# A change to a kernel

A Trainium2 kernel in raw Bass. Each change is traced through the code before it is run; then its result is given, and at the end why.

## The inputs

From the reference program:

~~~python
D_MODEL = 1024
BATCH = 1
SEQ = 256
DEPTH = 1
CHUNK = 64
Q_BLOCK = 128
HEAD_DIM = 64
D_MIX = D_MODEL
SB_HEADS = 8
SB_WIDTH = SB_HEADS * HEAD_DIM
RW_WIDTH = D_MIX - SB_WIDTH
RW_HEADS = RW_WIDTH // HEAD_DIM
DECAY_LORA = 64
AAA_LORA = 64
GATE_LORA = 128
RW_PROJ = 3 * RW_WIDTH + DECAY_LORA + AAA_LORA + GATE_LORA
PROJ_WIDTH = 3 * SB_WIDTH + RW_PROJ
D_FF = 2816
FFN_HALF = 0.5
RMS_EPS = 1e-6
LNX_EPS = 64e-5
GRID_W = 64
CTX_LEN = 256
EPS = 1e-6
N_HEADS = 8
HEAD_DIM_2 = D_MODEL // 16
QK_W = N_HEADS * 2 * HEAD_DIM_2
V_W = N_HEADS * 2 * HEAD_DIM_2
ATTN_SCALE = HEAD_DIM_2 ** -0.5
ROT_FREQS = HEAD_DIM_2 // 4
ROPE_BASE = 10000.0
LAMBDA_STD = 0.1
F_GROUPS = 4
F_GROUP_DIM = D_MODEL // 8
F_W = F_GROUPS * F_GROUP_DIM
Q_OFF = 0
K_OFF = Q_OFF + QK_W
V_OFF = K_OFF + QK_W
F_OFF = V_OFF + V_W
GA_OFF = F_OFF + F_W
GF_OFF = GA_OFF + D_MODEL
PROJ_W = GF_OFF + D_MODEL
N_GROUPS = 4
EXPERTS_PER_GROUP = 4
N_EXPERTS = N_GROUPS * EXPERTS_PER_GROUP
def setup_inputs(seed=0):
    out = dict(first_inputs(seed))
    for name, value in second_inputs(seed + 1).items():
        if name != "x":
            out[name + "_2"] = value
    return out
def setup_inputs(seed=0):
    import zlib
    import numpy as np
    out = dict(_drawn_inputs(seed))
    spreads = {}
    factors = {'sb_q_norm': 3.624,
     'sb_k_norm': 3.914,
     'rw_w2': 5.597,
     'rw_a0': 3.681,
     'rw_k_k': 4.615,
     'rw_k_a': 3.308,
     'rw_ln_w': 3.91,
     'rw_ln_b': 8.0,
     'norm_ffn2': 3.319,
     'b_mod_2': 3.524,
     'norm1_g_2': 8.0,
     'norm2_g_2': 6.545,
     'lam_q1_2': 64.0,
     'lam_k1_2': 64.0,
     'lam_q2_2': 5.192,
     'lam_k2_2': 4.702,
     'subln_g_2': 8.0,
     'b_router_group_2': 8.0,
     'b_router_expert_2': 8.0,
     'final_g_2': 8.106}
    for name, (base, spread) in spreads.items():
        noise = np.random.default_rng([zlib.crc32(name.encode()), seed]).standard_normal(out[name].shape)
        drawn = base * np.exp(spread * noise) if base else spread * noise
        out[name] = __import__('jax').numpy.asarray(drawn.astype(out[name].dtype))
    for name, factor in factors.items():
        out[name] = (out[name] * factor).astype(out[name].dtype)
    return out
~~~

## The kernel

This version passes the check below. Parts that the changes do not touch are left out, as marked.

~~~python
from contextlib import ExitStack
import numpy as np
import concourse.bass as bass
from concourse import mybir
P = 128
F32 = mybir.dt.float32
F32R = mybir.dt.float32r
U32 = mybir.dt.uint32
ACT = mybir.ActivationFunctionType
ALU = mybir.AluOpType
AX_X = mybir.AxisListType.X
T = 256
TT = T // P
D = 1024
KT = D // P
# ... lines 16 to 18 left out
CH = 64
# ... lines 20 to 23 left out
EPS = 1e-6
LNX_EPS = 64e-5
DECAY = float(np.exp(-0.5))
# ... lines 27 to 29 left out
HI_RING = 3
CONSTS = {}
def _columns(name, n, _at=[0]):
# ... lines 33 to 39 stand in the diff
def constant_table():
    c = np.zeros((P, N_CONST), np.float64)
    def put(name, a):
        at, n = CONSTS[name]
        c[:, at:at + n] = np.asarray(a).reshape(P, n)
    i = np.arange(P)
    put("ident", np.eye(P))
# ... lines 47 to 56 left out
    put("eps", np.tile([EPS, LNX_EPS], (P, 1)))
# ... lines 58 to 64 left out
    ang = (pos * inv[within % 16][:, None]).astype(np.float32).astype(np.float64)
    put("cos", np.cos(ang))
    put("sin", np.where((within % 32 < 16)[:, None], -np.sin(ang), np.sin(ang)))
    k = np.outer(i, i) % P
    put("dft_d", np.concatenate([np.cos(2 * np.pi * k / P), np.sin(2 * np.pi * k / P)], 1) / np.sqrt(T * P))
    kn = 2 * np.pi * (np.outer(tok, tok) % T) / T
    dn = np.stack([np.cos(kn), -np.sin(kn)], 1).reshape(TT, P, 2, T)
# ... lines 72 to 77 stand in the diff
    return c.astype(np.float32)
VECS = [("norm_ffn1", 8), ("norm_mix", 8), ("norm_ffn2", 8), ("norm1_g_2", 8), ("norm2_g_2", 8),
        ("sb_q_norm", 1), ("sb_k_norm", 1), ("sb_out_norm", 4), ("rw_mu", 14), ("rw_w0", 4), ("rw_a0", 4),
# ... lines 81 to 84 left out
for _n, _w in VECS:
# ... lines 86 to 90 left out
for _n, _w in ROWS:
# ... lines 92 to 112 left out
MATRICES = ["x", "ffn1_gate", "ffn1_up", "ffn1_down", "w_in", "rw_w2", "rw_a2", "rw_g2", "w_out", "ffn2_gate",
            "ffn2_up", "ffn2_down", "ctx_2", "w_mod_2", "w_in_2", "w_attn_out_2", "w_four_out_2", "w_out_2",
            "w_router_group_2", "w_router_expert_2", "w_exp_gate_2", "w_exp_up_2", "w_exp_down_2"]
def build(nc, a, out):
    ctx = ExitStack()
    with ctx:
        shared = {
            "act_mix": [("tanh_w", 1), ("sig_g", 1), ("sig_w", 4), ("sig_a", 4), ("decays", 3), ("w_end", 1),
                        ("kk_sq", 1), ("g_copied", 2), ("kk_norm", 1), ("q_sq", 1), ("q_root", 1), ("k_sq", 1),
# ... lines 122 to 140 stand in the diff
                                  ("scaled", 2, ("n1", "n2", "n3", "ctx", "n4", "n5")),
                                  ("turned", 4, ("n1", "n2", "n3", "ctx", "n4", "n5")),
                                  ("cols_a", 4, ("ctx", "n4", "n5")),
                                  ("cols_v", 4, ("ctx", "n4", "n5")),
# ... lines 145 to 149 left out
        for group, events in shared.items():
# ... lines 151 to 154 left out
        def S(name):
            group = base.get(name, (name, 0))[0]
            if group not in sems:
                sems[group] = ctx.enter_context(nc.semaphore(group))
            return sems[group]
        def W(name, n):
            before = base.get(name, (name, 0))[1]
            return S(name), n + before if before else n
        def sb(name, shape):
            return ctx.enter_context(nc.sbuf_tensor(name, shape, F32))
# ... lines 165 to 169 left out
        cst, cst_r = with_r("cst", [P, N_CONST])
        vec = sb("vec", [P, N_VEC])
        x = sb("x", [P, TT, D])
        hall, hall_r = with_r("hall", [P, 2, KT, T])
        gb, gb_r = with_r("gb", [P, 2, D])
        arena, arena_r = with_r("arena", [P, 27 * 1024])
        modc = sb("modc", [P, 48])
        small = sb("small", [P, 72])
        c_pad = sb("c_pad", [P, KT, 32])
        ps = ctx.enter_context(nc.psum_tensor("ps", [P, 8, 512], F32))
        def C(name):
            at, n = CONSTS[name]
            return cst[:, at:at + n]
# ... lines 183 to 185 left out
        def A(blk, n=1024, off=0):
            return arena[:, blk * 1024 + off:blk * 1024 + off + n]
# ... lines 188 to 191 left out
        ident, ones, head_mean = C("ident"), C("ones"), C("head_mean")
# ... lines 193 to 196 left out
        def rows(n):
# ... lines 198 to 208 left out
        def hi(n):
            if N_GATES <= n < N_FO:
                if (n - N_GATES) % 2:
                    past = CONSTS["causal"][0] + P
# ... lines 213 to 247 left out
        N_FO = N_WIN2 + 22
        N_AO = N_FO + 2
# ... lines 250 to 269 left out
        xn = A(25, 2048).rearrange("p (t n) -> p t n", t=TT)
# ... lines 271 to 300 left out
        ssum, rstd = small[:, 16:18], small[:, 18:20]
# ... lines 302 to 317 left out
        heads_sq, heads_rms = hall[:, 0], hall[:, 1]
        dft_mid = A(25, 2048).rearrange("p (t g n) -> p t g n", t=TT, g=4)
        four_hi, four_lo = (AR(j).rearrange("p (k n) -> p k n", k=4) for j in (13, 14))
        heads_hi, heads_lo, y_mix_hi, y_mix_lo = (AR(j, 2048).rearrange("p (k n) -> p k n", k=8)
                                                  for j in (23, 25, 2, 4))
# ... lines 323 to 340 stand in the diff
        gate_row = nc.dram_tensor("gate_row", (1, 2, D), F32, kind="Internal").ap()
        block = ctx.enter_context(nc.Block())
        w_four = a["w_four_out_2"].rearrange("(k p) n -> p k n", p=P)
# ... lines 344 to 350 left out
        def _(sp):
            def load(n, src, it=None, per=0):
                if n >= RING:
                    sp.wait_ge(*W("w_used", at(n - RING + 1, it, per)))
                view = slot(n).rearrange("p (k n) -> p k n", k=src.shape[1])
                sp.dma_start(view, src).then_inc(S(f"w_in_slot{n % RING}"), 16)
# ... lines 357 to 374 left out
            for t in range(TT):
                sp.dma_start(x[:, t, :], a["x"][t * P:(t + 1) * P, :]).then_inc(S(f"x_in{t}"), 16)
# ... lines 377 to 387 left out
                load(N_WIN2 + j, c256("w_in_2", c))
            for c in range(2):
# ... lines 390 to 395 stand in the diff
                def load_expert(m, src):
                    if first and m < RING:
                        sp.wait_ge(*W("w_used", N_EXP + m - RING + 1))
                    elif first:
                        if m == RING:
                            sp.wait_ge(*W("y_mix_lo", 4))
                            sp.wait_ge(*W("w_used", N_EXP))
                    else:
                        sp.wait_ge(*W("w_used", it * PAIR + (N_EXP + m - PAIR + 1)))
                    sp.dma_start(exp_slot(m).rearrange("p (k n) -> p k n", k=src.shape[1]), src).then_inc(
# ... lines 406 to 417 left out
            sp.wait_ge(*W("rounds", 1))
            n_r = sp.value_load(n_rounds[0:1, 0:1].bitcast(U32), min_val=1, max_val=4)
            with sp.Fori(E // 2 - 1, n_r * (E // 2)) as i:
                expert_pair((i % (E // 2)) * 2, i)
            sp.wait_ge(*W("final", 2))
# ... lines 423 to 426 left out
        def _(pool):
# ... lines 428 to 438 left out
            for j in range(5, 10):
                pool.wait_ge(*W("win_hi", j + 1))
                pool.tensor_tensor(lo_cols(N_WIN + j), cols(N_WIN + j), win_hi(j), ALU.subtract).then_inc(
# ... lines 442 to 444 left out
            for m in (inv_t, inv_tt):
                pool.tensor_copy(m, C("eye_st").unsqueeze(1).broadcast_to([P, 16, CH])).then_inc(S("inv_init"), 1)
            pool.wait_ge(*W("sb_expo", 4))
            for level in range(6):
                for t in range(TT):
# ... lines 450 to 453 left out
                    pool.tensor_tensor(level_a[level % 2][:, s8, :], ab_t[:, s8, :],
                                       C("levels")[:, level * CH:(level + 1) * CH].unsqueeze(1).broadcast_to(
# ... lines 456 to 459 left out
            pool.wait_ge(*W("gate_bias", 64))
            for j in range(4):
# ... lines 462 to 468 stand in the diff
        @block.tensor
        def _(pe):
# ... lines 471 to 474 left out
            def mm(out_, lhsT, rhs, start=True, stop=True, group=False):
                return pe.matmul(out_, lhsT, rhs, start=start, stop=stop, skip_group_check=group)
            def norm_transposes(tag, b0=0, src=None):
                for t in range(TT):
                    pe.wait_ge(*W(tag + "_scaled", t + 1))
                    for k in range(KT):
                        m = pe.transpose(ps[:, b0 + k // 2, (k % 2) * T + t * P:(k % 2) * T + (t + 1) * P],
                                         (xn if src is None else src)[:, t, k * P:(k + 1) * P], ident)
                        if t == TT - 1 and k % 2:
                            m.then_inc(S(tag + "_turned"), 1)
            def normed(tag):
                pe.wait_ge(*W(tag + "_cols_v", 4))
                pe.wait_ge(*W(tag + "_cols_a", 4))
# ... lines 488 to 492 left out
            def ffn(n0, tag):
                def half(n, bank, it, first=False):
# ... lines 495 to 548 left out
            def mod_part(i):
# ... lines 550 to 557 left out
                at_ = 256 * (vec_ % 2)
# ... lines 559 to 890 left out
            def values(h):
# ... lines 892 to 924 left out
            dft_n = C("dft_n").rearrange("p (t c n) -> p t c n", t=TT, c=2)
# ... lines 926 to 933 left out
            for c in range(2):
# ... lines 935 to 941 left out
                m.then_inc(S("w_used"), 1)
            for c in range(4):
# ... lines 944 to 952 left out
                m.then_inc(S("w_used"), 1)
            for c in range(4):
# ... lines 955 to 957 left out
                for f, t in last_first(c == 3, range(2)):
                    for h in range(2):
                        m = mm3(ps[:, 2 * t + h, :],
                                [y[:, 2 * c + f, t * P:(t + 1) * P] for y in (y_mix_hi, y_mix_lo)],
                                [w[:, f, h * 512:(h + 1) * 512] for w in (hi_rows(n), lo_rows(n))],
# ... lines 963 to 991 stand in the diff
                pe.wait_ge(*W("pick_t", i + 1))
                for t in range(TT):
                    for h in range(2):
                        m = mm(ps[:, 4 + 2 * t + h, :], pick_t[:, t, :], y_e[:, h * 512:(h + 1) * 512], start=False,
                               stop=False, group=True)
                    if sem:
                        m.then_inc(S(sem), 1)
# ... lines 999 to 1006 stand in the diff
                        m = mm(ps[:, 2 + k // 4, (k % 4) * P:(k % 4 + 1) * P], xn[:, t, k * P:(k + 1) * P],
                               pick[:, t, :], start=t == 0, stop=t == 1)
# ... lines 1009 to 1020 stand in the diff
                        for k in range(4):
                            for e in range(2):
                                m = mm(ps[e * SLOTS:(e + 1) * SLOTS, w, :],
                                       h_sel[:, 4 * c + k, e * SLOTS:(e + 1) * SLOTS], two[e][:, k, :],
                                       start=c == 0 and k == 0, stop=c == 1 and k == 3, group=True)
                                if k == 3:
                                    m.then_inc(S("w_used"), 1)
# ... lines 1028 to 1041 left out
                pe.wait_ge(*W("h_sel_v", i * 4 + 8))
                pe.wait_ge(*W("h_sel_a", i * 4 + 8))
# ... lines 1044 to 1062 left out
        def _(act):
            def f(out_, in_, func, **kw):
                return act.activation(out_, in_, func, **kw)
            def fetch(func):
                f(small[:, 70:71], EPS_COL, func)
            def norm(tag):
                for t in range(TT):
                    if tag == "n1":
                        act.wait_ge(*W(f"x_in{t}", 16))
                    else:
                        act.wait_ge(*W(norm_after[tag], 2 * (t + 1)))
                    f(xn[:, t, :], x[:, t, :], ACT.Square, accum_out=ssum[:, t:t + 1]).then_inc(S(tag + "_ss"), 1)
                    act.wait_ge(*W(tag + "_ss", t + 1))
                    f(rstd[:, t:t + 1], ssum[:, t:t + 1], ACT.Sqrt, scale=1.0 / D, bias=EPS_COL).then_inc(
                        S(tag + "_root"), 1)
            def norm_cols(tag, gain, shift=None, b0=0, c=1):
                for k in range(4, 8):
                    act.wait_ge(*W(tag + "_turned", k // 2 + 1))
                    f(hall[:, c, k, :], ps[:, b0 + k // 2, (k % 2) * T:(k % 2 + 1) * T], ACT.Identity,
                      scale=gain(k), bias=shift(k) if shift else 0.0).then_inc(S(tag + "_cols_a"), 1)
            def norm_cols_hi(tag, gain):
                for k in range(KT):
                    act.wait_ge(*W(tag + "_turned", k // 2 + 1))
                    f(h_hi[:, k, :], ps[:, 4 + k // 2, (k % 2) * T:(k % 2 + 1) * T], ACT.Copy,
                      scale=gain(k)).then_inc(S(tag + "_hi"), 1)
# ... lines 1088 to 1164 left out
            for k in range(4):
                act.wait_ge(*W("lora_w", k // 2 + 1))
                f(sig_w[:, k, :], ps[:, 4 + k // 2, (k % 2) * T:(k % 2 + 1) * T], ACT.Sigmoid,
                  bias=V("rw_w0", k)).then_inc(S("sig_w"), 1)
            for k in range(4):
                act.wait_ge(*W("lora_a", k // 2 + 1))
                f(av[:, k, :], ps[:, 6 + k // 2, (k % 2) * T:(k % 2 + 1) * T], ACT.Sigmoid,
                  bias=V("rw_a0", k)).then_inc(S("sig_a"), 1)
# ... lines 1173 to 1303 left out
            for t in range(TT):
# ... lines 1305 to 1307 left out
                f(small[:, 24 + t:25 + t], small[:, 22 + t:23 + t], ACT.Sqrt, scale=1.0 / D,
                  bias=EPS_COL).then_inc(S("ctx_root"), 1)
            def mod(j, k):
                return modc[:, 8 * j + k:8 * j + k + 1]
            def ctx_columns():
                act.wait_ge(*W("mod_cols", 3))
                act.wait_ge(*W("ctx_turned", 4))
                for k in range(4, 8):
                    f(ctx_h[:, k, :], ps[:, 4 + k // 2, (k % 2) * T:(k % 2 + 1) * T], ACT.Identity,
                      scale=mod(5, k), bias=mod(4, k)).then_inc(S("ctx_cols_a"), 1)
# ... lines 1318 to 1357 left out
            def attend(h):
                for t in range(TT):
# ... lines 1360 to 1363 left out
                    for i in range(2):
                        f(probs[n % 4][:, i, :], ps[:, 4 + 2 * t + i, :], ACT.Exp, scale=HD ** -0.5,
                          bias=small[:, 28 + 2 * t + i:29 + 2 * t + i],
                          accum_out=small[:, 36 + 2 * (n % 4) + i:37 + 2 * (n % 4) + i]).then_inc(S("att_p"), 1)
            def keep_head(h):
                act.wait_ge(*W("att_o", h + 1))
                f(heads[:, h, :], ps[:, 1, 0:T], ACT.Copy).then_inc(S("heads_kept"), 1)
            def square_heads(first, last):
                act.wait_ge(*W("heads_kept", last))
                f(heads_sq[:, first:last, :], heads[:, first:last, :], ACT.Square).then_inc(S("heads_sq"), 1)
            attend(0)
            act.wait_ge(*W("lam_sum", 1))
            f(small[:, 32:34], ps[:, 1, 0:2], ACT.Exp).then_inc(S("lam_exp"), 1)
            keep_product(13)
            for h in range(8):
# ... lines 1379 to 1386 left out
                for t in range(TT):
                    act.wait_ge(*W("att_turned", 2 * h + t + 1))
                    if h >= 2 and t == 0:
                        act.wait_ge(*W("att_o", h - 1))
                    f(att_t[h % 2][:, :, t * P:(t + 1) * P], ps[:, 2 + t, :].rearrange("p (k n) -> p k n", k=4),
                      ACT.Copy).then_inc(S("att_t"), 1)
            keep_product(21)
# ... lines 1394 to 1405 stand in the diff
                for g in range(2):
                    act.wait_ge(*W("dft_1", 2 * t + g + 1))
                    f(dft_mid[:, t, 2 * g:2 * g + 2, :], halves(2 * t + g), ACT.Copy).then_inc(S("dft_mid"), 1)
            for j in range(4):
                act.wait_ge(*W("heads_ss", j + 1))
                f(heads_rms[:, 2 * j:2 * j + 2, :], halves(4 + j), ACT.Sqrt, scale=1.0 / P,
                  bias=EPS_COL).then_inc(S("heads_root"), 1)
            for g in range(2):
                act.wait_ge(*W("dft_2", g + 1))
                if g == 0:
                    act.wait_ge(*W("dft_mid", 4))
                f(four_t[:, 2 * g:2 * g + 2, :], halves(g), ACT.Copy).then_inc(S("four_t"), 1)
                act.wait_ge(*W("four_t", g + 1))
                f(four_hi[:, 2 * g:2 * g + 2, :], four_t[:, 2 * g:2 * g + 2, :], ACT.Copy).then_inc(S("four_hi"), 1)
# ... lines 1420 to 1423 left out
            for n in range(N_AO, N_O2):
                split(n)
                if n == N_AO:
                    for j in range(2):
                        s4 = slice(4 * j, 4 * j + 4)
                        act.wait_ge(*W("heads_normed", j + 1))
                        f(heads_hi[:, s4, :], heads[:, s4, :], ACT.Copy).then_inc(S("heads_hi"), 1)
            for c in range(4):
                s2 = slice(2 * c, 2 * c + 2)
                split(N_O2 + c)
# ... lines 1434 to 1446 stand in the diff
            n_r = act.value_load(n_rounds[0:1, 0:1].bitcast(U32), min_val=1, max_val=4)
            def select():
                for k in range(4, 8):
                    f(h_sel[:, k, :], ps[:, 3, (k - 4) * P:(k - 3) * P], ACT.Identity, scale=mod(3, k),
                      bias=mod(2, k)).then_inc(S("h_sel_a"), 1)
            act.wait_ge(*W("gathered", 3))
            select()
            with act.Fori(0, n_r * (E // 2)) as i:
                act.wait_ge(*W("w_used", i * 12 + (N_EXP + 4)))
                f(by_twos(hs, "f p"), by_twos(ps[:, 0, :], "p f"), ACT.Silu).then_inc(S("hs_silu"), 1)
                act.wait_ge(*W("w_used", i * 12 + (N_EXP + 8)))
                act.wait_ge(*W("gathered", i * 2 + 5))
                select()
                act.wait_ge(*W("hs_turned", i + 1))
                f(hs_t, ps[:, 0, :].rearrange("p (k n) -> p k n", k=4), ACT.Copy).then_inc(S("hs_t"), 1)
                act.wait_ge(*W("w_used", i * 12 + (N_EXP + 12)))
                f(y_e[:, 0:512], ps[:, 2, :], ACT.Copy).then_inc(S("y_kept_a"), 1)
            fetch(ACT.Sqrt)
            for t in range(TT):
                act.wait_ge(*W("x5_done", 2 * (t + 1)))
                f(gated[:, t, :], x[:, t, :], ACT.Square, accum_out=ssum[:, t:t + 1]).then_inc(S("n6_ss"), 1)
                act.wait_ge(*W("n6_ss", t + 1))
                f(rstd[:, t:t + 1], ssum[:, t:t + 1], ACT.Sqrt, scale=1.0 / D, bias=EPS_COL).then_inc(
                    S("n6_root"), 1)
        @block.vector
        def _(v):
            steps = [0]
            def link(ins):
                steps[0] += 1
                ins.then_inc(S("v_step"), 1)
                v.wait_ge(*W("v_step", steps[0]))
            stt, ts, tt = v.scalar_tensor_tensor, v.tensor_scalar, v.tensor_tensor
            def norm_rows(tag):
                for t in range(TT):
                    v.wait_ge(*W(tag + "_root", t + 1))
                    link(v.reciprocal(rstd[:, t:t + 1], rstd[:, t:t + 1]))
                    o, src = xn[:, t, :], x[:, t, :]
                    if tag == "n5":
                        o = o.rearrange("q (c k p) -> q c k p", c=2, k=4)
                        src = src.rearrange("q (c p k) -> q c k p", c=2, k=4)
                    ts(o, src, rstd[:, t:t + 1], None, ALU.mult).then_inc(S(tag + "_scaled"), 1)
# ... lines 1488 to 1495 left out
            def norm_cols(tag, gain, shift=None, b0=0, c=1):
                for k in range(4):
                    v.wait_ge(*W(tag + "_turned", k // 2 + 1))
                    src = ps[:, b0 + k // 2, (k % 2) * T:(k % 2 + 1) * T]
                    o = hall[:, c, k, :]
                    if shift:
                        m = ts(o, src, gain(k), shift(k), ALU.mult, ALU.add)
                    else:
                        m = ts(o, src, gain(k), None, ALU.mult)
                    m.then_inc(S(tag + "_cols_v"), 1)
# ... lines 1506 to 1508 left out
                    v.wait_ge(*(W("w_used", used) if t else W("tile_0", tile_0_of[tag])))
# ... lines 1510 to 1547 left out
            def mod_columns():
                for q, r, j, gain in ((0, 0, 0, None), (0, 1, 4, None), (1, 0, 1, "norm1_g_2"),
# ... lines 1550 to 1552 left out
                    if q < 2:
                        turned = ps[:, 0, q * 256:(q + 1) * 256].rearrange(
# ... lines 1555 to 1557 left out
                    else:
                        for h in range(2):
                            half_ = slice(h * HD, (h + 1) * HD)
                            turned = ps[half_, 1, 16 * (q - 2):16 * (q - 1)].rearrange(
# ... lines 1562 to 1750 left out
            def mod(j, k):
                return modc[:, 8 * j + k:8 * j + k + 1]
# ... lines 1753 to 1842 left out
            for j in range(2):
# ... lines 1844 to 1847 left out
                stt(ho, ho, small[:, 44:45], heads_rms[:, s4, :], ALU.mult, ALU.mult).then_inc(S("heads_normed"), 1)
# ... lines 1849 to 1851 left out
                tt(heads_lo[:, s4, :], ho, heads_hi[:, s4, :], ALU.subtract).then_inc(S("heads_lo"), 1)
            v.wait_ge(*W("gates_sig", 2))
            for c in range(2):
                v.wait_ge(*W("w_used", N_FO + c + 1))
# ... lines 1856 to 1859 left out
            for c in range(4):
                s2 = slice(2 * c, 2 * c + 2)
                if c == 0:
                    split(N_AO + 3)
                v.wait_ge(*W("w_used", N_AO + c + 1))
                link(tt(ga[:, s2, :], ga[:, s2, :], ps[:, 4 + c, :].rearrange("p (f n) -> p f n", f=2), ALU.mult))
                tt(y_mix[:, s2, :], y_mix[:, s2, :], ga[:, s2, :], ALU.add).then_inc(S("y_mix"), 1)
                split(N_O2 + c)
                v.wait_ge(*W("y_mix_hi", c + 1))
# ... lines 1869 to 1874 stand in the diff
                                W("tile_0", 4)))
                    for h in range(2):
                        s = slice(h * 512, (h + 1) * 512)
# ... lines 1878 to 1885 stand in the diff
            b16 = lambda m: m.unsqueeze(2).broadcast_to([P, TT, 16])
# ... lines 1887 to 1946 stand in the diff
                        p_ = pos_tab[:, bass.ds(i * 4 + (2 * e + t), 1)]
                        m = ts(pick[:, t, e * SLOTS:(e + 1) * SLOTS], C("iota"), p_, None, ALU.is_equal)
                m.then_inc(S("picked"), 1)
            def build_pick_g(i):
                for t in range(TT):
                    for e in range(2):
                        p_ = pos_tab[:, bass.ds(i * 4 + (2 * e + t), 1)]
                        g_ = gate_tab[:, bass.ds(i * 4 + (2 * e + t), 1)]
                        m = ts(pick_g[:, t, e * SLOTS:(e + 1) * SLOTS], C("iota"), p_, g_, ALU.is_equal, ALU.mult)
                m.then_inc(S("picked_g"), 1)
            def select():
                for k in range(4):
# ... lines 1959 to 1976 stand in the diff
                build_pick_g(i + 1)
                v.wait_ge(*W("w_used", i * 12 + (N_EXP + 12)))
                v.tensor_copy(y_e[:, 512:1024], ps[:, 3, :]).then_inc(S("y_kept_v"), 1)
            add_gated("x5_done", 1, 4)
            v.wait_ge(*W("final_gain", 1))
            for t in range(TT):
                v.wait_ge(*W("n6_root", t + 1))
                link(v.reciprocal(rstd[:, t:t + 1], rstd[:, t:t + 1]))
                stt(xn[:, t, :].rearrange("p (b n) -> p b n", b=2), x[:, t, :].rearrange("p (b n) -> p b n", b=2),
                    rstd[:, t:t + 1], ps[:, 0:2, :], ALU.mult, ALU.mult).then_inc(S("final"), 1)
# ... lines 1987 to 2000 left out
~~~

## The check

Each version is built for the chip and then run in the instruction-level simulator with its race detector on. The run must end, and the outputs must be finite and agree with the reference within bounds. A version can fail by a data race, a semaphore race, a deadlock, NaN or inf, wrong values, a read of memory that it has not written, or a refusal by the build. The simulator fills memory that was never written with NaN and refuses most reads of bytes that still belong to an earlier tile. The race detector takes semaphore waits and drains, with what follows from them, as order. Queue order serves between TensorE's matmuls and transposes, except in the row-tile case below; on another engine it does not order a compute instruction's write after an earlier compute instruction's read, whatever the distance. It also counts as data races, when nothing orders them, two engines on one PSUM bank and 32-partition quadrant, reads included; two matmuls from different row tiles of one tiling mode into one bank and quadrant; and two Pool instructions in which different Q7 cores both read or both write the same 16 partitions, the cores being counted from each operand's start partition. A wait on an engine's compute instruction covers its earlier compute instructions. Most reads of SBUF or PSUM bytes last written under another tensor's name are refused, padding included.

## Change 1, to the kernel above

~~~diff
--- before.py
+++ after.py
@@ -33,7 +33,7 @@
     CONSTS[name] = (_at[0], n)
     _at[0] += n
     return _at[0]
-for _n, _w in (("ident", 128), ("eps", 2), ("ones", 128), ("dft_d", 256), ("dft_n", 1024), ("iota", 64), ("rev", 16), ("half", 2), ("neg_half", 2),
+for _n, _w in (("ident", 128), ("eps", 2), ("ones", 128), ("dft_d", 256), ("dft_n", 1024), ("iota", 64), ("rev", 16), ("fold", 32), ("half", 2), ("neg_half", 2),
                ("causal", 384), ("head_mean", 128), ("neg_tri", 128), ("neg_ones", 128), ("causal_add", 384),
                ("levels", 6 * 64), ("strict", 64), ("incl", 64), ("cos", 256), ("sin", 256), ("eye_st", 64)):
     N_CONST = _columns(_n, _w)
@@ -72,6 +72,7 @@
     put("dft_n", dn.transpose(1, 0, 2, 3))
     half = (i[:, None] // CH == np.arange(2)[None, :]) * 1.0
     put("half", half)
+    put("fold", i[:, None] % 32 == np.arange(32)[None, :])
     put("neg_half", -half)
     put("iota", np.tile(np.arange(64), (P, 1)))
     put("rev", np.tile(16 - np.arange(16), (P, 1)))
@@ -122,19 +123,20 @@
                         ("b_tok", 2), ("k_root", 1), ("k_tok", 2)],
             "act_rms": [("sbo_sq", 2), ("sbo_root", 1), ("y_sq", 2), ("y_root", 1)],
             "act_tail": [("dft_mid", 4), ("gates_sig", 2), ("heads_hi", 2), ("y_mix_hi", 4),
-                         ("route_exp", 2)],
+                         ("route_c0", 1), ("route_exp", 2)],
             "pe_mix": [("lora_w", 2), ("lora_a", 2), ("lora_g", 2), ("kk_ms", 2), ("bonus_sum", 2),
                        ("q_ms", 2), ("v_turned", 2), ("b_turned", 2), ("k_ms", 2), ("k_turned", 2),
                        ("gram_b", 4), ("gram_k", 4)],
             "pe_rms": [("sbo_ms", 2), ("y_mean", 2), ("y_var", 2)],
-            "pe_tail": [("dft_1", 4), ("heads_ss", 4), ("dft_2", 2), ("logits", 1), ("places", 1), ("moe_sum", 2),
+            "pe_tail": [("dft_1", 4), ("heads_ss", 4), ("dft_2", 2), ("route_bias", 1), ("logits_t", 2), ("logits", 1), ("places", 2), ("moe_sum", 2),
                         ("final_gain", 1)],
                         "dve_mix": [("cum", 2), ("kk_raw", 4), ("bonus_prod", 1), ("kk_unit", 1), ("b_bar", 1), ("k_bar", 1),
                         ("arz", 4), ("bonus_v", 1), ("q_ready", 1), ("v_tok", 4), ("kn", 1), ("gram_b_masked", 8),
                         ("gram_k_masked", 8)],
             "dve_out": [("sb_out", 4), ("y_centred", 2), ("rw_out", 1)],
             "dve_tail": [("lam_prod", 1), ("head_gain", 1), ("y_four", 2), ("y_mix", 4),
-                         ("route_max", 1), ("route_diff", 1), ("chosen", 1), ("tables", 10), ("rounds", 1)],
+                         ("route_w", 1), ("route_shift", 1), ("n5_inv", 2),
+                         ("route_max", 1), ("chosen", 1), ("route_diff", 1), ("tables", 10), ("rounds", 1)],
         }
         for what, count, tags in (("ss", 2, ("n1", "n2", "n3", "ctx", "n4", "n5", "n6")),
                                   ("root", 2, ("n1", "n2", "n3", "ctx", "n4", "n5", "n6")),
@@ -323,18 +325,24 @@
         y_mix = A(4, 2048).rearrange("p (k n) -> p k n", k=8)
         gated = A(6, 2048).rearrange("p (t n) -> p t n", t=TT)
         SLOTS = 64
-        w_route, row_f = A(9, 160).rearrange("p (k n) -> p k n", k=KT), A(9, 1044, 160)[0:1, :]
+        past = CONSTS["causal"][0] + P
+        row_f, zero_blk = cst[0:1, past:past + 1044], cst[:, past + 1044:past + 1172]
+        w_route = cst[:, past + 1172:past + 1332].rearrange("p (k n) -> p k n", k=KT)
+        logits_t = cst[:, past + 1332:past + 1588]
+        w_gain = c_pad
+        w_shift, shift_sum = A(9, 160).rearrange("p (k n) -> p k n", k=KT), A(9, 20, 160)
+        logit_bias, logit = A(9, 20, 192), A(9, 64, 224).rearrange("p (t n) -> p t n", t=TT)
+        x4_t = hall[:, 1]
         h_sel = A(0).rearrange("p (k n) -> p k n", k=KT)
         hs, hs_t = A(1, 512), A(1, 512, 512).rearrange("p (k n) -> p k n", k=4)
         def by_twos(m, order):
             return m.rearrange(f"q (c {order}) -> q c f p", c=2, f=2)
-        y_e = A(2)
+        y_e = A(10)
         pick, pick_g = (A(3, 256, j).rearrange("p (t n) -> p t n", t=TT) for j in (0, 256))
-        pick_t = A(3, 256, 512).rearrange("p (t n) -> p t n", t=TT)
+        pick_t = cst[:, past + 1588:past + 1844].rearrange("p (t n) -> p t n", t=TT)
         pos_tab, gate_tab = A(4, 136), A(4, 136, 136)
         n_rounds = A(4, 1, 272)
         rt = lambda j, n=32: A(8, n, 32 * j)
-        zero_blk = A(7, 128)
         EPS_COL, LNX_COL = C("eps")[:, 0:1], C("eps")[:, 1:2]
         def banks(b0):
             return ps[:, b0:b0 + 2, :].rearrange("p b (f n) -> p (b f) n", f=2)
@@ -390,6 +398,12 @@
                 load(N_FO + c, w_four[:, :, c * 512:(c + 1) * 512])
             for c in range(4):
                 load(N_AO + c, c256("w_attn_out_2", c))
+            sp.wait_ge(*W("w_used", N_FO))
+            for at_, n, name in ((0, 4, "w_router_group_2"), (4, 16, "w_router_expert_2")):
+                for c in range(2):
+                    sp.dma_start(w_route[:, 4 * c:4 * c + 4, at_:at_ + n],
+                                 a[name].rearrange("(c p k) n -> c p k n", c=2, p=P)[c]).then_inc(S("route_in"), 16)
+            sp.dma_start(row_f, a["rows"][:, 0:1044]).then_inc(S("route_in"), 16)
             for c in range(4):
                 load(N_O2 + c, r256("w_out_2", c))
             def expert_pair(e0, it, first=False):
@@ -462,7 +476,8 @@
                 gates = mod_rows.rearrange("p (v n) -> p v n", n=256)[32 * j:32 * j + 1, 2:6:3, :]
                 pool.tensor_tensor(gates, gates, gate_bias[32 * j:32 * j + 1, :, :], ALU.add).then_inc(
                     S("gates_biased"), 1)
-            pool.wait_ge(*W("x4_done", 4))
+            pool.wait_ge(*W("att_o", 8))
+            pool.wait_ge(*W("w_used", N_AO + 2))
             pool.memset(y_e, 0.0).then_inc(S("y_kept_v"), 1)
             pool.memset(pick_t, 0.0).then_inc(S("pick_t"), 1)
             pool.memset(zero_blk, 0.0).then_inc(S("zeros"), 1)
@@ -963,29 +978,41 @@
                                 start=c == 0 and f == 0, stop=c == 3 and f == 1, group=True)
                     if c == 3 and (f, t) == (1, 0):
                         m.then_inc(S("tile_0"), 1)
+                        pe.wait_ge(*W("route_shift", 1))
+                        mm(ps[:, 7, 0:20], ones, shift_sum).then_inc(S("route_bias"), 1)
                 m.then_inc(S("w_used"), 1)
-            norm_transposes("n5", 4)
-            normed("n5")
-            pe.wait_ge(*W("route_in", 80))
             for t in range(TT):
-                for k in range(KT):
-                    mm(ps[:, 0, 32 * t:32 * t + 20], hall[:, 1, k, t * P:(t + 1) * P], w_route[:, k, :],
-                       start=k == 0, stop=False)
-                m = mm(ps[:, 0, 32 * t:32 * t + 20], ones[0:1, :], row_f[:, 1024:1044], start=False)
+                for c in range(2):
+                    pe.wait_ge(*W("x4_done", 2 * t + c + 1))
+                    if t == 1 and c == 1:
+                        pe.wait_ge(*W("route_c0", 1))
+                    quarter = x[:, t, c * 512:(c + 1) * 512].rearrange("q (p k) -> q k p", k=4)
+                    for k in range(4):
+                        m = pe.transpose(ps[:, 4 + 2 * t + c, k * P:(k + 1) * P], quarter[:, k, :], ident)
+                    m.then_inc(S("n5_turned"), 1)
+            pe.wait_ge(*W("route_w", 1))
+            for t in range(TT):
+                pe.wait_ge(*(W("n5_cols_v", 2) if t else W("n5_cols_a", 2)))
+                for c in range(2):
+                    for g in range(4):
+                        m = mm(ps[32 * g:32 * g + 32, 2 * t, 0:P], w_gain[:, 4 * c + g, :],
+                               x4_t[:, 4 * c + g, t * P:(t + 1) * P], start=c == 0, stop=c == 1, group=True)
+                m.then_inc(S("logits_t"), 1)
+            for t in range(TT):
+                pe.wait_ge(*(W("logits_kept_v", 1) if t else W("logits_kept_a", 1)))
+                m = mm(ps[:, 1, 32 * t:32 * t + 20], logits_t[:, t * P:(t + 1) * P], C("fold")[:, 0:20])
             m.then_inc(S("logits"), 1)
+            pe.wait_ge(*W("zeros", 1))
+            for b in range(4):
+                m = mm(ps[:, 4 + b, :], zero_blk, cst[:, 0:512], stop=False, group=True)
+            m.then_inc(S("gathered"), 1)
             pe.wait_ge(*W("chosen", 1))
             before = C("causal")[:, 0:P]
             sel = rt(4).rearrange("p (t e) -> p t e", t=TT)
-            mm(ps[:, 1, 0:16], before, sel[:, 0, :])
-            mm(ps[:, 1, 16:32], before, sel[:, 1, :], stop=False)
-            mm(ps[:, 1, 16:32], ones, sel[:, 0, :], start=False)
-            mm(ps[:, 1, 32:48], ones, sel[:, 0, :], stop=False)
-            mm(ps[:, 1, 32:48], ones, sel[:, 1, :], start=False).then_inc(S("places"), 1)
-            pe.wait_ge(*W("zeros", 1))
-            pe.wait_ge(*W("x4_done", 4))
-            for b in range(4):
-                m = mm(ps[:, 4 + b, :], zero_blk, cst[:, 0:512], stop=False, group=True)
-            m.then_inc(S("gathered"), 1)
+            mm(ps[:, 1, 0:32], before, rt(4), stop=False)
+            mm(ps[:, 1, 16:32], ones, sel[:, 0, :], start=False).then_inc(S("places"), 1)
+            mm(ps[:, 0, 32:48], ones, sel[:, 0, :], stop=False)
+            mm(ps[:, 0, 32:48], ones, sel[:, 1, :], start=False).then_inc(S("places"), 1)
             def scatter(i, sem=None):
                 pe.wait_ge(*W("y_kept_v", i + 1))
                 pe.wait_ge(*W("y_kept_a", i + 1))
@@ -999,8 +1026,6 @@
             def expert_weight(m, i):
                 sem, before = exp_loaded(m)
                 pe.wait_ge(sem, i * 16 + (before + 16))
-            pe.wait_ge(*W("rounds", 1))
-            n_r = pe.value_load(n_rounds[0:1, 0:1].bitcast(U32), min_val=1, max_val=4)
             def gather():
                 for k in range(KT):
                     for t in range(TT):
@@ -1009,12 +1034,15 @@
                     if k % 4 == 3:
                         m.then_inc(S("gathered"), 1)
             pe.wait_ge(*W("picked", 1))
+            pe.wait_ge(*W("n5_scaled", 2))
             gather()
+            pe.wait_ge(*W("rounds", 1))
+            n_r = pe.value_load(n_rounds[0:1, 0:1].bitcast(U32), min_val=1, max_val=4)
             with pe.Fori(0, n_r * (E // 2)) as i:
-                pe.wait_ge(*W("h_sel_v", i * 4 + 4))
-                pe.wait_ge(*W("h_sel_a", i * 4 + 4))
                 for w in range(2):
                     for c in range(2):
+                        if w == 0:
+                            pe.wait_ge(*(W("h_sel_a", i * 4 + 4) if c else W("h_sel_v", i * 4 + 4)))
                         two = [exp_slot(4 * w + 2 * c + e).rearrange("p (k n) -> p k n", k=4) for e in range(2)]
                         for e in range(2):
                             expert_weight(4 * w + 2 * c + e, i)
@@ -1394,12 +1422,6 @@
             square_heads(0, 7)
             keep_head(7)
             square_heads(7, 8)
-            routes = w_route.rearrange("p (c k) n -> p c k n", c=2)
-            for at_, n, name in ((0, 4, "w_router_group_2"), (4, 16, "w_router_expert_2")):
-                for c in range(2):
-                    act.dma_start(routes[:, c, :, at_:at_ + n],
-                                  a[name].rearrange("(c p k) n -> c p k n", c=2, p=P)[c]).then_inc(S("route_in"), 16)
-            act.dma_start(row_f, a["rows"][:, 0:1044]).then_inc(S("route_in"), 16)
             split(N_FO)
             act.wait_ge(*W("att_turned", 16))
             for t in range(TT):
@@ -1434,13 +1456,31 @@
                 act.wait_ge(*W("y_mix", c + 1))
                 f(y_mix_hi[:, s2, :], y_mix[:, s2, :], ACT.Copy).then_inc(S("y_mix_hi"), 1)
             fetch(ACT.Sqrt)
-            norm("n5")
-            norm_cols("n5", lambda k: mod(3, k), lambda k: mod(2, k), 4)
+            act.wait_ge(*W("route_bias", 1))
+            f(logit_bias, ps[:, 7, 0:20], ACT.Copy).then_inc(S("route_c0"), 1)
+            for t in range(TT):
+                act.wait_ge(*W("x4_done", 2 * t + 2))
+                f(xn[:, t, :], x[:, t, :], ACT.Square, accum_out=ssum[:, t:t + 1]).then_inc(S("n5_ss"), 1)
+                act.wait_ge(*W("n5_ss", t + 1))
+                f(rstd[:, t:t + 1], ssum[:, t:t + 1], ACT.Sqrt, scale=1.0 / D, bias=EPS_COL).then_inc(
+                    S("n5_root"), 1)
+                if t == 0:
+                    for c in range(2):
+                        act.wait_ge(*W("n5_turned", c + 1))
+                        f(x4_t[:, 4 * c:4 * c + 4, 0:P], ps[:, 4 + c, :].rearrange("p (k n) -> p k n", k=4),
+                          ACT.Copy).then_inc(S("n5_cols_a"), 1)
+            act.wait_ge(*W("logits_t", 1))
+            f(logits_t[:, 0:P], ps[:, 0, 0:P], ACT.Copy).then_inc(S("logits_kept_a"), 1)
+            for t in range(TT):
+                act.wait_ge(*W("n5_inv", t + 1))
+                f(xn[:, t, :].rearrange("q (c k p) -> q c k p", c=2, k=4),
+                  x[:, t, :].rearrange("q (c p k) -> q c k p", c=2, k=4), ACT.Copy,
+                  scale=rstd[:, t:t + 1]).then_inc(S("n5_scaled"), 1)
             fetch(ACT.Exp)
             act.wait_ge(*W("route_max", 1))
             f(rt(7, 8), rt(6, 8), ACT.Exp).then_inc(S("route_exp"), 1)
             act.wait_ge(*W("route_diff", 1))
-            f(rt(9, 2), rt(8, 2), ACT.Exp).then_inc(S("route_exp"), 1)
+            f(rt(9, 2), rt(24, 2), ACT.Exp).then_inc(S("route_exp"), 1)
             act.wait_ge(*W("y_kept_v", 1))
             act.sem_inc(S("y_kept_a"), 1)
             act.wait_ge(*W("rounds", 1))
@@ -1869,6 +1909,12 @@
                 tt(y_mix_lo[:, s2, :], y_mix[:, s2, :], y_mix_hi[:, s2, :], ALU.subtract).then_inc(
                     S("y_mix_lo"), 1)
             v.wait_ge(*W("gates_kept", 16))
+            v.wait_ge(*W("route_in", 80))
+            of_mod = lambda j: modc[:, 8 * j:8 * j + 8].unsqueeze(2).broadcast_to([P, KT, 20])
+            tt(w_gain[:, :, 0:20], w_route, of_mod(3), ALU.mult).then_inc(S("route_w"), 1)
+            link(tt(w_shift, w_route, of_mod(2), ALU.mult))
+            link(v.tensor_reduce(shift_sum, w_shift.rearrange("p k n -> p n k"), AX_X, ALU.add))
+            tt(shift_sum[0:1, :], shift_sum[0:1, :], row_f[:, 1024:1044], ALU.add).then_inc(S("route_shift"), 1)
             def add_gated(tag, gate, b0, used=None):
                 for t in range(TT):
                     v.wait_ge(*(W("moe_sum", t + 1) if used is None else W("w_used", used) if t else
@@ -1878,8 +1924,15 @@
                         link(tt(gated[:, t, s], ps[:, b0 + 2 * t + h, :], gb[:, gate, s], ALU.mult))
                         tt(x[:, t, s], x[:, t, s], gated[:, t, s], ALU.add).then_inc(S(tag), 1)
             add_gated("x4_done", 0, 0, N_O2 + 4)
-            norm_rows("n5")
-            norm_cols("n5", lambda k: mod(3, k), lambda k: mod(2, k), 4)
+            for c in range(2):
+                v.wait_ge(*W("n5_turned", 3 + c))
+                v.tensor_copy(x4_t[:, 4 * c:4 * c + 4, P:2 * P],
+                              ps[:, 6 + c, :].rearrange("p (k n) -> p k n", k=4)).then_inc(S("n5_cols_v"), 1)
+            for t in range(TT):
+                v.wait_ge(*W("n5_root", t + 1))
+                v.reciprocal(rstd[:, t:t + 1], rstd[:, t:t + 1]).then_inc(S("n5_inv"), 1)
+            v.wait_ge(*W("logits_t", 2))
+            v.tensor_copy(logits_t[:, P:2 * P], ps[:, 2, 0:P]).then_inc(S("logits_kept_v"), 1)
             r16 = lambda j: rt(j).rearrange("p (t e) -> p t e", t=TT)
             r4 = lambda j: rt(j, 8).rearrange("p (t e) -> p t e", t=TT)
             r1 = lambda j: rt(j, 2)
@@ -1887,60 +1940,73 @@
             b4 = lambda m: m.unsqueeze(2).broadcast_to([P, TT, 4])
             rev16 = C("rev").unsqueeze(1).broadcast_to([P, TT, 16])
             rev4 = C("rev")[:, 0:4].unsqueeze(1).broadcast_to([P, TT, 4])
-            logit = ps[:, 0, 0:64].rearrange("p (t n) -> p t n", t=TT)
             BIG = 1e30
-            def first_of(o, values, top, rev, bc, tmp, best):
-                link(tt(tmp, values, bc(top), ALU.is_equal))
-                link(tt(tmp, tmp, rev, ALU.mult))
-                link(v.tensor_reduce(best, tmp, AX_X, ALU.max))
-                link(tt(o, rev, bc(best), ALU.is_equal))
+            def step(ins):
+                steps[0] += 1
+                ins.then_inc(S("v_step"), 1)
+                return steps[0]
+            def after(n):
+                v.wait_ge(*W("v_step", n))
             v.wait_ge(*W("logits", 1))
-            link(v.tensor_copy(r4(0), logit[:, :, 0:4]))
-            link(v.tensor_copy(r16(1), logit[:, :, 4:20]))
-            link(v.tensor_reduce(r1(2), r4(0), AX_X, ALU.max))
-            tt(r4(6), r4(0), b4(r1(2)), ALU.subtract).then_inc(S("route_max"), 1)
-            first_of(r4(3), r4(0), r1(2), rev4, b4, r4(4), r1(5))
-            e44 = lambda m: m.rearrange("p t (g e) -> p (t g) e", g=4)
-            gsel = rt(3, 8).unsqueeze(2).broadcast_to([P, 8, 4])
-            link(tt(e44(r16(10)), e44(r16(1)), gsel, ALU.mult))
-            link(ts(rt(11, 8), rt(3, 8), 1.0, BIG, ALU.subtract, ALU.mult))
-            link(tt(e44(r16(10)), e44(r16(10)), rt(11, 8).unsqueeze(2).broadcast_to([P, 8, 4]), ALU.add))
-            link(v.tensor_reduce(r1(12), r16(10), AX_X, ALU.max))
-            first_of(r16(13), r16(10), r1(12), rev16, b16, r16(14), r1(5))
-            link(stt(rt(10), rt(13), -BIG, rt(10), ALU.mult, ALU.add))
-            link(v.tensor_reduce(r1(15), r16(10), AX_X, ALU.max))
-            first_of(r16(16), r16(10), r1(15), rev16, b16, r16(14), r1(5))
-            tt(r1(8), r1(15), r1(12), ALU.subtract).then_inc(S("route_diff"), 1)
+            v.wait_ge(*W("route_c0", 1))
+            v.wait_ge(*W("n5_inv", 2))
+            for t in range(TT):
+                n = step(stt(logit[:, t, 0:20], ps[:, 1, 32 * t:32 * t + 20], rstd[:, t:t + 1], logit_bias, ALU.mult,
+                             ALU.add))
+            after(n)
+            of_group, of_expert = logit[:, :, 0:4], logit[:, :, 4:20].rearrange("p t (g e) -> p t g e", g=4)
+            rev44 = C("rev")[:, 0:4].unsqueeze(1).unsqueeze(1).broadcast_to([P, TT, 4, 4])
+            e44 = lambda j: rt(j).rearrange("p (t g e) -> p t g e", t=TT, g=4)
+            g8 = lambda j: rt(j, 8).rearrange("p (t g) -> p t g", t=TT)
+            b44 = lambda j: g8(j).unsqueeze(3).broadcast_to([P, TT, 4, 4])
+            e = step(v.tensor_reduce(g8(12), of_expert, AX_X, ALU.max))
+            g = step(v.tensor_reduce(r1(2), of_group, AX_X, ALU.max))
+            after(e)
+            e = step(tt(e44(14), of_expert, b44(12), ALU.is_equal))
+            after(g)
+            tt(r4(6), of_group, b4(r1(2)), ALU.subtract).then_inc(S("route_max"), 1)
+            g = step(tt(r4(1), of_group, b4(r1(2)), ALU.is_equal))
+            after(e)
+            e = step(tt(e44(14), e44(14), rev44, ALU.mult))
+            after(g)
+            g = step(tt(r4(1), r4(1), rev4, ALU.mult))
+            after(e)
+            e = step(v.tensor_reduce(g8(11), e44(14), AX_X, ALU.max))
+            after(g)
+            g = step(v.tensor_reduce(r1(5), r4(1), AX_X, ALU.max))
+            after(e)
+            e = step(tt(e44(13), rev44, b44(11), ALU.is_equal))
+            after(g)
+            g = step(tt(r4(3), rev4, b4(r1(5)), ALU.is_equal))
+            after(e)
+            e = step(stt(e44(10), e44(13), -BIG, of_expert, ALU.mult, ALU.add))
+            after(e)
+            e = step(v.tensor_reduce(g8(15), e44(10), AX_X, ALU.max))
+            g = step(tt(e44(13), e44(13), b44(3), ALU.mult))
+            after(e)
+            e = step(tt(e44(14), e44(10), b44(15), ALU.is_equal))
+            g = step(tt(g8(8), g8(15), g8(12), ALU.subtract))
+            after(e)
+            e = step(tt(e44(14), e44(14), rev44, ALU.mult))
+            after(g)
+            g = step(tt(g8(8), g8(8), g8(3), ALU.mult))
+            after(e)
+            e = step(v.tensor_reduce(g8(11), e44(14), AX_X, ALU.max))
+            after(e)
+            e = step(tt(e44(16), rev44, b44(11), ALU.is_equal))
+            after(e)
+            e = step(tt(e44(16), e44(16), b44(3), ALU.mult))
+            after(e)
             tt(rt(4), rt(13), rt(16), ALU.add).then_inc(S("chosen"), 1)
-            v.wait_ge(*W("route_exp", 2))
-            link(v.tensor_reduce(r1(17), r4(7), AX_X, ALU.add))
-            link(ts(r1(18), r1(9), 1.0, None, ALU.add))
-            link(tt(r1(17), r1(17), r1(18), ALU.mult))
-            link(v.reciprocal(r1(17), r1(17)))
-            link(tt(r1(18), r1(17), r1(9), ALU.mult))
-            link(tt(r16(13), r16(13), b16(r1(17)), ALU.mult))
-            link(tt(r16(16), r16(16), b16(r1(18)), ALU.mult))
-            link(tt(rt(19), rt(13), rt(16), ALU.add))
+            v.tensor_reduce(r1(24), g8(8), AX_X, ALU.add).then_inc(S("route_diff"), 1)
             v.wait_ge(*W("chosen", 1))
+            p = step(ts(rt(21), rt(4), 1.0, 1e6, ALU.subtract, ALU.mult))
+            turned = lambda m: m.rearrange("p (t e) -> p e t", t=TT)
+            tab = lambda m, r: m[:, 32 * r:32 * r + 32].rearrange("p (e t) -> p e t", t=TT)
             v.wait_ge(*W("places", 1))
             link(tt(rt(20), rt(4), ps[:, 1, 0:32], ALU.mult))
-            link(ts(rt(21), rt(4), 1.0, 1e6, ALU.subtract, ALU.mult))
-            link(tt(rt(20), rt(20), rt(21), ALU.add))
-            turned = lambda m: m.rearrange("p (t e) -> p e t", t=TT)
-            for r in range(4):
-                tab = lambda m: m[:, 32 * r:32 * r + 32].rearrange("p (e t) -> p e t", t=TT)
-                ts(tab(pos_tab), turned(rt(20)), -float(SLOTS * r), None, ALU.add).then_inc(S("tables"), 1)
-                v.tensor_copy(tab(gate_tab), turned(rt(19))).then_inc(S("tables"), 1)
-            ts(pos_tab[:, 128:136], C("iota")[:, 0:8], 0.0, None, ALU.mult).then_inc(S("tables"), 1)
-            ts(gate_tab[:, 128:136], C("iota")[:, 0:8], 0.0, None, ALU.mult).then_inc(S("tables"), 1)
-            link(v.tensor_reduce(rt(22, 1), ps[:, 1, 32:48], AX_X, ALU.max))
-            for r in range(1, 4):
-                m = ts(rt(23, 4)[:, r:r + 1], rt(22, 1), float(SLOTS * r), None, ALU.is_gt)
-            link(m)
-            link(v.tensor_reduce(rt(22, 1), rt(23, 4)[:, 1:4], AX_X, ALU.add))
-            link(ts(rt(22, 1), rt(22, 1), 1.0, None, ALU.add))
-            v.tensor_copy(n_rounds.bitcast(U32), rt(22, 1)).then_inc(S("rounds"), 1)
-            v.wait_ge(*W("tables", 10))
+            tt(tab(pos_tab, 0), turned(rt(20)), turned(rt(21)), ALU.add).then_inc(S("tables"), 1)
+            v.wait_ge(*W("tables", 1))
             def build_pick(i):
                 for t in range(TT):
                     for e in range(2):
@@ -1959,18 +2025,45 @@
                     ts(h_sel[:, k, :], ps[:, 2, k * P:(k + 1) * P], mod(3, k), mod(2, k), ALU.mult,
                        ALU.add).then_inc(S("h_sel_v"), 1)
             build_pick(0)
+            v.wait_ge(*W("places", 2))
+            link(v.tensor_reduce(rt(22, 1), ps[:, 0, 32:48], AX_X, ALU.max))
+            for r in range(1, 4):
+                m = ts(rt(23, 4)[:, r:r + 1], rt(22, 1), float(SLOTS * r), None, ALU.is_gt)
+            link(m)
+            link(v.tensor_reduce(rt(22, 1), rt(23, 4)[:, 1:4], AX_X, ALU.add))
+            link(ts(rt(22, 1), rt(22, 1), 1.0, None, ALU.add))
+            v.tensor_copy(n_rounds.bitcast(U32), rt(22, 1)).then_inc(S("rounds"), 1)
+            v.wait_ge(*W("gathered", 2))
+            select()
+            for r in range(1, 4):
+                ts(tab(pos_tab, r), tab(pos_tab, 0), -float(SLOTS * r), None, ALU.add).then_inc(S("tables"), 1)
+            ts(pos_tab[:, 128:136], C("iota")[:, 0:8], 0.0, None, ALU.mult).then_inc(S("tables"), 1)
+            v.wait_ge(*W("tables", 5))
+            v.wait_ge(*W("gathered", 3))
+            build_pick(1)
+            v.wait_ge(*W("route_exp", 2))
+            link(v.tensor_reduce(r1(17), r4(7), AX_X, ALU.add))
+            link(ts(r1(18), r1(9), 1.0, None, ALU.add))
+            link(tt(r1(17), r1(17), r1(18), ALU.mult))
+            link(v.reciprocal(r1(17), r1(17)))
+            link(tt(r1(18), r1(17), r1(9), ALU.mult))
+            link(tt(r16(13), r16(13), b16(r1(17)), ALU.mult))
+            link(tt(r16(16), r16(16), b16(r1(18)), ALU.mult))
+            link(tt(rt(19), rt(13), rt(16), ALU.add))
+            for r in range(4):
+                v.tensor_copy(tab(gate_tab, r), turned(rt(19))).then_inc(S("tables"), 1)
+            ts(gate_tab[:, 128:136], C("iota")[:, 0:8], 0.0, None, ALU.mult).then_inc(S("tables"), 1)
+            v.wait_ge(*W("tables", 10))
             build_pick_g(0)
-            v.wait_ge(*W("gathered", 3))
-            select()
-            build_pick(1)
             v.wait_ge(*W("rounds", 1))
             n_r = v.value_load(n_rounds[0:1, 0:1].bitcast(U32), min_val=1, max_val=4)
             with v.Fori(0, n_r * (E // 2)) as i:
                 v.wait_ge(*W("w_used", i * 12 + (N_EXP + 8)))
                 v.wait_ge(*W("hs_silu", i + 1))
                 tt(by_twos(hs, "f p"), by_twos(hs, "f p"), by_twos(ps[:, 1, :], "p f"), ALU.mult).then_inc(S("hs"), 1)
+                v.wait_ge(*W("gathered", i * 2 + 4))
+                select()
                 v.wait_ge(*W("gathered", i * 2 + 5))
-                select()
                 build_pick(i + 2)
                 v.wait_ge(*W("pick_turned", i + 1))
                 v.tensor_copy(pick_t, ps[:, 1, 0:T].rearrange("p (t n) -> p t n", t=TT)).then_inc(S("pick_t"), 1)
~~~

### Trace

1. Inventory, in diff order.
- Constants gain `fold`, 32 columns ahead of `causal`.
- Group lists: `act_tail` gains `route_c0`; `pe_tail` gains `route_bias`, `logits_t` 2 and `places` 2; `dve_tail` gains `route_w`, `route_shift` and `n5_inv` 2, with `chosen` before `route_diff`.
- Buffers: `row_f`, `zero_blk`, `w_route`, `logits_t`, `pick_t` move into `cst` past the first `causal` block; `y_e` moves to A(10); `w_gain` is `c_pad`; A(9) holds shift and logit tiles; `x4_t` is `hall[:, 1]`.
- SP takes the five `route_in` DMAs; Pool memsets earlier.
- PE: bias in bank 7, raw x transposes in 4-7, transposed logits in 0 and 2, fold in bank 1, places in banks 1 and 0, earlier gather, split `h_sel` waits.
- ACT: bias copy, t=0 columns, `xn` scaling.
- DVE: folded weights, t=1 columns, routing with `step`/`after`, reordered tables, `rounds`, `select`.

2. Layout of `cst`. From `past`: causal rest 256, head_mean, neg_tri and neg_ones 384, causal_add 384, levels 384, strict and incl 128, cos and sin 512, eye_st 64, total 2112. The new tiles end at 1844, and are disjoint at 1044, 1172, 1332 and 1588. Are older contents still read? `hi(n)` for `N_GATES <= n < N_FO` already places weights there, and SP waits `W("w_used", N_FO)`, so those readers are done. Pool waits `att_o` 8 and `w_used` N_AO+2, after rotary and gate work. The `ident` to `causal[0:P]` columns are untouched. `fold` adds 128 bytes per partition.

3. A(10) for `y_e`. The old `row_f` was 1044 columns at offset 160 of block 9, so it reached 180 columns into block 10; that block was free from after `att_o`. The remaining columns' earlier users are left out. Pool's wait on `att_o` 8 fits them.

4. Algebra. `quarter` maps d = 512c + 4p + k to plane 4c+k, the layout of the `w_route` DMA and of the old permuted `xn`; `modc` is indexed alike. `w_gain` times x, times rstd, plus sum(w·shift) plus the row bias equals the old logits. Partition 32g+n holds group g's share of n, and `fold` sums i%32 == n. Columns 20:32 of `c_pad` are older data under its own name (the write is left out) and meet zeros in `fold[:, 0:20]`, provided they are finite, as the earlier matmul operand.

5. Tiles in bank 0. For t=0, g=0..3 write partitions 0, 32, 64, 96, with `start` at c=0. The Trainium skill's PSUM page says first_mm clears only the quadrants written, so c=0 of g=3 does not disturb g=0. K is 128 throughout, so no row tiles differ.

6. Bank order. Bank 7: the bias matmul waits `route_shift`, after DVE's last `y_mix` read of bank 7. ACT reads it, increments `route_c0`, and PE waits that before transposing t=1, c=1 there. Banks 4,5 are read by ACT (`n5_cols_a` 2), 6,7 by DVE (`n5_cols_v` 2); PE waits both before the zero matmuls. Bank 0 is read by ACT, bank 2 by DVE; PE waits `logits_kept_a` and `logits_kept_v` before the fold matmuls. Bank 1 is rewritten after `chosen`, which follows DVE's logits read. DVE reads bank 1 after `places` 1 while PE writes bank 0: different banks.

7. Places. `mm(ps[:, 1, 0:32], before, rt(4), stop=False)` gives both tiles' prefixes; the second adds tile 0's total to 16:32, whose bits are set. Values are right. Columns 0:16 never see a stop of their own: last_mm has no hardware effect; how the group check treats it is not stated. It stays a small risk.

8. Removed `route_in` wait on PE. `row_f` is still read for the final gain. PE waits `route_shift`, and DVE waited `route_in` 80 before it. Five DMAs give 80, a full count. Does PE stalling mid-projection deadlock? DVE needs `y_mix` (earlier), `gates_kept` and SP's DMAs; SP needs only `w_used` N_FO. The `gates_kept` producers are not fully printed, though gates precede this projection.

9. Shared counts of `dve_tail`, with B before `tables`. Increments: table r0 (B+1), rounds (B+2), r1-r3 (B+5), pos iota (B+6), gate r0-r3 (B+10), gate iota (B+11). `W("rounds", 1)` is B+11. Is the early rounds increment a fault? The `tables` 5 wait passes at r3, one short of the pos iota, but `build_pick(1)` reads columns 4..7 only, from r0. The `tables` 10 wait passes after gate r3, and `build_pick_g(0)` reads 0..3. All consumers of `rounds` wait for the eleventh, after every table. All increments are DVE's.

10. Deadlock around the later `rounds`. DVE needs `gathered` 3 and `route_exp` 2 first. PE gathers before its `rounds` wait, and ACT's exponentials precede its own. The first gather waits `picked` 1 and `n5_scaled` 2, from DVE and ACT. `n5_scaled` now comes from ACT in a group DVE incremented before; ACT's increment follows `n5_inv`, hence those.

11. DVE hazards. `after(e)` before each rewrite of rt(14) covers its reader. rt(13) is multiplied after the stt that read it was waited. rt(11) is rewritten after its reader's wait. rt(3) is complete before the e wait ahead of `b44(3)`. rt(8)'s product is older than later waited steps, so `route_diff` is safe. rt(24) ends at column 800 of A(8). On masks, -BIG removes each group's best, and multiplying by rt(3) keeps the selected group: the same pair as before.

12. Operand shapes. The 4-D `tt` forms have three free dims, as `by_twos` in the passing loop has. The `stt` on `e44(10)` also has three; its outer dims merge to at most two. The Trainium skill does not give stt's pattern limit. ACT `Copy` with a column scale is used in `norm_cols_hi`.

13. Loop. Trip 0: `select` waits `gathered` 4 and reads bank 2 while PE writes bank 3; `build_pick` waits 5. Trip i is 2i+4, 2i+5, matching two increments. PE's c=0 uses planes 0-3 (`h_sel_v`), c=1 planes 4-7 (`h_sel_a`). Bank 0's DVE read precedes `rounds`, which PE awaits.

14. `xn`. Square's write is closed by `n5_ss`; scaling then follows `n5_inv`, and gather waits `n5_scaled` 2. PE no longer reads `xn` for transposes.

15. Weighing. No fault was followed to failure. The riskiest new access is the reuse of `cst` past `causal`, closed by `sp.wait_ge(*W("w_used", N_FO))` and Pool's two waits. Remaining doubts are stt dims, the unstopped columns and hidden users of block 10. The forecast is a pass.

Verdict before the run: it passes the check (chance of passing: 77 in 100).

### Result

The version passed the check. It also gave the right result on a Trainium2 chip.

## Why change 1 passed

A near version failed with a data race:

~~~text
RaceCondition: Single-core race (core 0)
WRITE(arena) without proper synchronization with prior op READ(arena) which is PE instruction #6471, but this WRITE is only synchronized with PE instructions through #6464.
Prior Instruction I-6697 :  PE Matmult out=[dt.float32@ps_set+1920:[[4096, 128], [1, 128]]] in=[dt.float32@arena_set+3072:[[27648, 128], [1, 128]], dt.float32@arena_set+26496:[[27648, 128], [1, 128]]] start_tensor_calc=True stop_tensor_calc=False tile_size=(128, 128) tile_position=(0, 0) 
[cut]
~~~

From that version to this one:

~~~diff
--- before.py
+++ after.py
@@ -2040,4 +2040,5 @@
             ts(pos_tab[:, 128:136], C("iota")[:, 0:8], 0.0, None, ALU.mult).then_inc(S("tables"), 1)
             v.wait_ge(*W("tables", 5))
+            v.wait_ge(*W("gathered", 3))
             build_pick(1)
             v.wait_ge(*W("route_exp", 2))
@@ -2063,4 +2064,5 @@
                 v.wait_ge(*W("gathered", i * 2 + 4))
                 select()
+                v.wait_ge(*W("gathered", i * 2 + 5))
                 build_pick(i + 2)
                 v.wait_ge(*W("pick_turned", i + 1))
~~~

The easiest place to break is `pick` in A(3). The change starts `select()` after half a gather, and the next `build_pick` overwrites `pick` soon after. For the first gather, `gathered` 1 is the zero matmuls, 2 follows k=3 and 3 follows k=7. `v.wait_ge(*W("gathered", 2))` therefore frees bank 2 for `select()`, but k=4..7 still read `pick` for bank 3. `v.wait_ge(*W("gathered", 3))` before `build_pick(1)` holds the write back; in the loop `i * 2 + 5` does so before `build_pick(i + 2)`.

The near version lacks both waits. In its message, output offset 1920 is 1536 + 384, k=7 in bank 3; input 3072 is `pick` at t=0; input 26496 is 25600 + 896, `xn` at t=0, k=7. With two matmuls per k, this is seven after the one that raises `gathered` to 2, and 6464 + 7 = 6471. The writer is not named; `build_pick(1)` is likely, since it comes first. A failure with only the loop wait missing was not run.

The deciding rule, from the code and the message: a DVE rewrite must wait for PE's last read, and the half count covers only k=0..3.

The trace in hindsight. The forecast was right. Step 13 came nearest, with "`build_pick` waits 5", and step 10 listed `gathered` 3, but neither said that k=4..7 still read `pick`; step 15 named the `cst` reuse instead.

Step 8, "SP needs only `w_used` N_FO", is not shown: the `load` calls queued ahead also wait on `w_used`, up to N_AO + 4 - RING for the last. With N_AO = N_FO + 2 that is more than N_FO unless RING is at least 6, and RING is not printed. Step 12, "its outer dims merge", is false for `of_expert`: t steps 32 while g spans 4 × 4 = 16, so g and e merge instead.

Steps 2, 3, 4 and 8 lean partly on left-out lines. The pass settles the doubts over the `stt` shape, the columns without a stop and block 10.

To carry over. When a wait for a whole gather is split so that one output bank can be consumed early, check every buffer the remaining matmuls still read. Any rewrite of such an input needs a wait that covers the last of those matmuls, such as the full count, in the prologue and in the loop.
